# A change to a kernel

A Trainium2 kernel in raw Bass. Each change is traced through the code before it is run; then its result is given, and at the end why.

## The inputs

From the reference program:

~~~python
D_MODEL = 1024
BATCH = 1
SEQ = 512
DEPTH = 2
A_HEADS = 4
A_DK = 128
A_DV = 128
A_KD = A_HEADS * A_DK
A_WIDTH = A_HEADS * A_DV
A_CHUNK = 64
B_Q_HEADS = 8
B_KV_HEADS = 2
B_HEAD_DIM = 64
B_WIDTH = B_Q_HEADS * B_HEAD_DIM
B_KV_WIDTH = B_KV_HEADS * B_HEAD_DIM
WINDOW = 128
ROPE_DIM = B_HEAD_DIM // 4
ROPE_THETA = 500000.0
AB_IN_WIDTH = 2 * A_KD + 2 * A_WIDTH + B_WIDTH + 2 * B_KV_WIDTH
AB_OUT_WIDTH = A_WIDTH + B_WIDTH
POOL_WINDOWS = (2, 4, 8, 16)
POOL_GROUPS = 4
POOL_GROUP = D_MODEL // POOL_GROUPS
D_FF = 2816
CONV_WIDTH = 3
N_EVEN = (DEPTH + 1) // 2
N_ODD = DEPTH // 2
ALPHA = (2.0 * DEPTH) ** 0.25
BETA = (8.0 * DEPTH) ** -0.25
LN_EPS = 1e-5
RMS_EPS = 1e-6
F32 = jnp.float32
GRID_W = 64
CTX_LEN = 256
N_EVEN_2 = (DEPTH + 1) // 2
N_ODD_2 = DEPTH // 2
EPS = 1e-6
RWKV_HEAD = 64
RWKV_HEADS = (3 * D_MODEL // 4) // RWKV_HEAD
RWKV_W = RWKV_HEADS * RWKV_HEAD
LORA_W = 64
LORA_A = 64
FOUR_GROUPS = 4
FOUR_W = D_MODEL - RWKV_W
MIX_W = RWKV_W + FOUR_W
def setup_inputs(seed=0):
    out = dict(first_inputs(seed))
    for name, value in second_inputs(seed + 1).items():
        if name != "x":
            out[name + "_2"] = value
    return out
def setup_inputs(seed=0):
    import zlib
    import numpy as np
    out = dict(_drawn_inputs(seed))
    spreads = {}
    factors = {'hgrn_norm_g': 8.0,
     'attn_sinks': 8.0,
     'pool_scale': 8.0,
     'ffn_conv_b': 7.052,
     'ev_w2_2': 5.269,
     'ev_lnx_b_2': 4.407}
    for name, (base, spread) in spreads.items():
        noise = np.random.default_rng([zlib.crc32(name.encode()), seed]).standard_normal(out[name].shape)
        drawn = base * np.exp(spread * noise) if base else spread * noise
        out[name] = __import__('jax').numpy.asarray(drawn.astype(out[name].dtype))
    for name, factor in factors.items():
        out[name] = (out[name] * factor).astype(out[name].dtype)
    return out
~~~

## The kernel

This version passes the check below. Parts that the changes do not touch are left out, as marked.

~~~python
from contextlib import ExitStack
import math
import numpy as np
import concourse.bass as bass
from concourse import mybir
F32 = mybir.dt.float32
I32 = mybir.dt.int32
ALU = mybir.AluOpType
ACT = mybir.ActivationFunctionType
AX = mybir.AxisListType
P = 128
D = 1024
DT = D // P
T = 512
TC = 256
TA = T + TC
# ... lines 17 to 22 left out
AH = 4
BH, BD = 8, 64
RT = 6
# ... lines 26 to 30 left out
CH = 128
LEVELS = 7
# ... lines 33 to 37 left out
    ("norm_pre", 16), ("norm_post", 16),
    ("mu", 20), ("rw", 9 * RT),
    ("decay", 16),
]
CONSTS = [("ident", P), ("ones", P), ("eps", 5)]
FIRST_CONSTS = [
# ... lines 44 to 50 stand in the diff
    ("ax_cos", T), ("ax_sin", T), ("swap64", P), ("incl_up", P), ("strict_low", P),
]
DFT = [("c512", 4 * T), ("s512", 4 * T), ("c256", 2 * TC), ("s256", 2 * TC), ("f64", 2 * P)]
def offsets(items):
    at, out = 0, {}
# ... lines 56 to 65 left out
def constants():
    p = np.arange(P)
    t = {}
    t["ident"] = np.eye(P)
# ... lines 70 to 72 left out
    for m in range(P):
        if m % 64 < 8:
            perm[m + 8, m] = 1
        elif m % 64 < 16:
# ... lines 77 to 82 left out
    t["type4"] = (p[:, None] % 4 == np.arange(4)[None])
    t["type2"] = (p[:, None] % 2 == np.arange(2)[None])
# ... lines 85 to 87 left out
        same = p[:, None] // n == p[None] // n
        low[:, m] = same & (p[:, None] % n >= n // 2) & (p[None] % n < n // 2)
    t["up"] = low.transpose(2, 1, 0).reshape(P, -1)
    k = np.arange(256)
    rel = p[:, None] + 128 - k[None]
    t["band"] = np.where((rel >= 0) & (rel < 128), 0.0, -1e30)
    w = np.array(POOL_WINDOWS)[:, None]
    t["pool_fix"] = np.broadcast_to((w / np.minimum(np.arange(16)[None] + 1, w)).reshape(1, -1), (P, 64))
# ... lines 96 to 102 stand in the diff
    c0, c1, cr = (np.concatenate([np.asarray(t[n], np.float32) for n, _ in group], 1) for group in (CONSTS, FIRST_CONSTS, RW_CONSTS))
    q = {"swap64": t["swap64"], "incl_up": p[:, None] <= p[None], "strict_low": p[:, None] > p[None]}
    q["dist_f"] = np.maximum(p[None] - p[:, None], 0)
    q["dist_b"] = np.maximum(p[:, None] - p[None], 0)
    q["pos1"] = np.broadcast_to(p[None] + 1, (P, P))
    q["pos1r"] = np.broadcast_to(P - p[None], (P, P))
# ... lines 109 to 113 left out
    q["ax_cos"] = np.concatenate([np.cos(ang), np.cos(ang)])
    q["ax_sin"] = np.concatenate([-np.sin(ang), np.sin(ang)])
    c2 = np.concatenate([np.asarray(q[n], np.float32) for n, _ in CONSTS2], 1)
# ... lines 117 to 127 left out
PE, DVE, ACTE, POOL = "pe_done", "dve_done", "act_done", "pool_done"
# ... lines 129 to 140 left out
        self.ps = ctx.enter_context(nc.psum_tensor("ps", [P, 8, 512], F32))
# ... lines 142 to 144 left out
    def says(self, key, *event):
        self.count[key] += 1
        self.mark(key, *event)
        return self.sems[key], 1
# ... lines 149 to 152 left out
    def mark(self, key, *event):
        if event:
            assert event not in self.events, event
            self.events[event] = (key, self.count[key])
    def when(self, *event):
        key, value = self.known.get(event, (PE, 1))
        assert value > 0, event
        return self.sems[key], value
    def now(self, key):
        return self.sems[key], self.count[key]
    def at(self, name, shape, place=None):
# ... lines 164 to 177 left out
        at, size = P_AT[name]
        return self.par[:, at + a:at + a + (size - a if n is None else n)]
    def c(self, name, a=0, n=None):
        at, size = C_AT[name]
        return self.cst[:, at + a:at + a + (size - a if n is None else n)]
    def f(self, name, a=0, n=None):
        at, size = C1_AT[name]
        return self.cst1[:, at + a:at + a + (size - a if n is None else n)]
    def r(self, name, a=0, n=None):
        at, size = R_AT[name]
        return self.rwc[:, at + a:at + a + (size - a if n is None else n)]
# ... lines 189 to 196 left out
def flat_ps(k, bank, n):
    return flat(k.ps[:, bank:bank + 2, :])[:, 0:n]
# ... lines 199 to 363 left out
def rows_dve(k, st, name, gate, sq, between, bank=lambda n: n % 4):
    v, R, XA = k.nc.vector, k.R, k.XA
    for n in range(DT):
# ... lines 367 to 370 left out
        if n == 3:
            v.wait_ge(*k.now(DVE))
            v.tensor_tensor(sq[:, 0:2, :], R[:, 0:2, :], R[:, 2:4, :], ALU.add).then_inc(*k.says(DVE, st, "half"))
        if n == 4:
            v.wait_ge(*k.when(st, "half sum"))
# ... lines 376 to 382 left out
        if n == 6:
# ... lines 384 to 386 left out
            v.tensor_tensor(sq[:, 0:2, :], sq[:, 0:2, :], sq[:, 4:6, :], ALU.add).then_inc(*k.says(DVE, st, "squares added"))
# ... lines 388 to 399 left out
def rows_hook(k, st, name, sq, kt):
    pe, ones = k.nc.tensor, k.c("ones")
    def hook(n, b, kk):
        if n == 5 and kk == 0:
            pe.wait_ge(*k.when(st, "half"))
            for j in range(2):
                mm = pe.matmul(k.ps[:, C_BANK, :], ones, sq[:, j, :], start=(j == 0), stop=(j == 1))
            mm.then_inc(*k.says(PE, st, "half sum"))
        if n == DT - 1 and kk == 3 * kt // 4:
# ... lines 409 to 412 left out
            pe.wait_ge(*k.when(st, "squares added"))
# ... lines 414 to 480 left out
    bank, s = PRODUCT_AT[j]
    return k.ps[:, 4 * (n % 2) + bank, s * HALF:(s + 1) * HALF]
def left_sums_dve(k, l, n):
    v, A, S = k.nc.vector, left_blocks(k, l, n), k.LS[n % 2]
# ... lines 485 to 489 left out
    v.tensor_tensor(S[:, 2, :, :], A[0, 0], A[1, 0], ALU.subtract).then_inc(*k.says(DVE))
    settled(k, v.tensor_tensor(S[:, 0, :, :], A[1, 0], A[1, 1], ALU.add))
    settled(k, v.tensor_tensor(S[:, 1, :, :], S[:, 0, :, :], A[0, 0], ALU.subtract))
    v.tensor_tensor(S[:, 3, :, :], A[0, 1], S[:, 1, :, :], ALU.subtract).then_inc(*k.says(DVE, "left sums", l, n))
# ... lines 494 to 502 left out
def ffn_pe(k, l):
# ... lines 504 to 506 left out
    for n in range(FT):
        g = k.slab(f"w_up{l}", n)
        A, S, R = left_blocks(k, l, n), k.LS[n % 2], k.RS4
# ... lines 510 to 556 left out
def ffn_act(k, l):
# ... lines 558 to 561 left out
    for n in range(FT):
# ... lines 563 to 565 left out
        a.copy(k.P1[:, n % 2, :], product(k, n, 1)).then_inc(*k.says(ACTE, "first product", l, n))
# ... lines 567 to 607 left out
    sums = rows_hook(k, st, name, k.down_sq, FT)
# ... lines 609 to 637 left out
NCH = T // CH
# ... lines 639 to 647 left out
        mm = pe.matmul(k.ps[:, bank, :], wv[:, kk, (i % 2) * P:(i % 2 + 1) * P], k.H[:, kk, 0:T], start=(kk == 0), stop=(kk == DT - 1))
# ... lines 649 to 651 left out
def ab_tile_act(k, tile, bank):
    a = k.nc.scalar
    a.wait_ge(*k.when("ab mm", tile))
    a.copy(k.Z[:, Z_OF[tile], :], k.ps[:, bank, :]).then_inc(*k.says(ACTE, "ab kept", tile))
def window_values_pe(k, bank):
# ... lines 657 to 661 left out
    mm.then_inc(*k.says(PE, "window values mm"))
    k.mark(PE, "slab used", g)
def window_values_act(k, bank):
    a = k.nc.scalar
    a.wait_ge(*k.when("window values mm"))
# ... lines 667 to 674 left out
        mm = pe.matmul(k.ps[:, 4 + t, 0:256], k.H[:, kk, t * P:(t + 1) * P], wv[:, kk, :], start=(kk == 0), stop=(kk == DT - 1))
# ... lines 676 to 691 left out
    raw, lb, one = k.p("lb_raw"), k.lbs[:, 0, :], k.lbs[:, 1, :]
# ... lines 693 to 753 left out
def level_gaps_dve(k, m):
    v, E = k.nc.vector, k.E[m % 2]
    half = 1 << m
# ... lines 757 to 769 left out
def level_kept_dve(k, m):
    v = k.nc.vector
    v.wait_ge(*k.when("level mm", m))
    scores = k.ps[:, 0:AH, :].rearrange("p h (c t) -> p (h c) t", t=CH)
    out = k.ATT[:].rearrange("p h (c t) -> p (h c) t", t=CH)
    mask = (k.f("up", m * P, P) if m < LEVELS else k.c("ident")).unsqueeze(1).broadcast_to([P, AH * NCH, CH])
# ... lines 776 to 826 left out
        rows, bank = slice(64 * r, 64 * r + 64), 4 + 2 * r
# ... lines 828 to 831 left out
def block_turn_pe(k, b):
    pe, e0 = k.nc.tensor, key_start(b) // P
    S = k.SM[b % 2]
# ... lines 835 to 840 left out
        bank = 4 + 2 * r
# ... lines 842 to 849 left out
        rows, bank = slice(64 * r, 64 * r + 64), 4 + 2 * r
# ... lines 851 to 856 left out
def block_maximum_dve(k, b):
    v, ks = k.nc.vector, key_start(b)
    w = 256 - ks
    S = k.SM[b % 2]
# ... lines 861 to 879 left out
    S, st = k.SM[b % 2], k.stats[:, b % 2, :, :]
# ... lines 881 to 893 left out
        v.tensor_scalar(k.DG[:, g, :], k.c("ident"), den[:, g:g + 1], None, ALU.mult).then_inc(*k.says(DVE))
# ... lines 895 to 898 left out
        bank = 4 + 2 * r
# ... lines 900 to 906 left out
        rows, bank = slice(64 * r, 64 * r + 64), 4 + 2 * r
        a.wait_ge(*k.when("attention mm", b, r))
        at = T + (b % 2) * P
# ... lines 910 to 979 left out
        mm = pe.matmul(o, k.VA[:, c, h * P:(h + 1) * P], k.ATT[:, h, c * CH:(c + 1) * CH], start=True, stop=(c == 0))
# ... lines 981 to 985 left out
    at = slice(c * CH, (c + 1) * CH)
# ... lines 987 to 1017 left out
        v.tensor_tensor(k.H[:, h, 0:T], k.E[1][:, h, :], k.B[:, h, :], ALU.mult).then_inc(*k.says(DVE, "mixed", h))
def mixer1_pe(k):
    pe = k.nc.tensor
    for j, bank in enumerate((0, 1, 4, 5)):
# ... lines 1022 to 1166 left out
def ab_out_pe(k):
    pe, st = k.nc.tensor, ("norm", 0, 0)
    sums = rows_hook(k, st, "ab_out", k.sq, DT)
# ... lines 1170 to 1182 left out
    for s in range(2):
        for kk in range(4):
            if s == 0:
                pe.wait_ge(*k.when("mixed", kk))
# ... lines 1187 to 1278 left out
    mm = pe.matmul(k.ps[:, MEAN_BANK, :], ones, k.R[:, r, :], start=(n == 0), stop=(n == DT - 1))
# ... lines 1280 to 1282 left out
    mm = pe.matmul(k.ps[:, SQUARE_BANK, :], ones, k.pool_sq[:, r, :], start=(n == 0), stop=(n == DT - 1))
# ... lines 1284 to 1365 left out
    mm = pe.matmul(k.ps[:, PRE_BANK, :], k.c("ones"), (k.sq, k.sq2)[layer][:, kk, :], start=(kk == 0), stop=(kk == DT - 1))
# ... lines 1367 to 1404 left out
def out_rstd_act(k, st, parts, bank=OUT_BANK):
# ... lines 1406 to 1427 left out
        mm = k.nc.tensor.matmul(k.ps[:, 2 * (n % 2) + b, 0:tn], wv[:, kk, (n % 2) * P:(n % 2 + 1) * P], k.O[:, kk, t0:t0 + tn],
                                start=(start and kk == depth[0]), stop=(stop and kk == depth[-1]))
    return mm
def last_head_pe(k):
# ... lines 1432 to 1436 left out
    pe.wait_ge(*k.when("out added", p))
# ... lines 1438 to 1443 left out
def even_out_pe(k):
    pe, st, ones = k.nc.tensor, EVEN_POST, k.c("ones")
    pe.wait_ge(*k.when("head done", RT - 1))
    for n in range(DT):
# ... lines 1448 to 1450 left out
        for b in range(2):
            if n < 2:
                mm = even_out_part_pe(k, n, b, (RT - 1,), False, True)
            elif n == DT - 1 and b == 1:
                even_out_part_pe(k, n, b, range(5), True, False)
                pe.wait_ge(*k.when(st, "squares added", 5))
# ... lines 1457 to 1547 left out
CK = 64
NK = TA // CK
NU = 2 * NK
SLOTS = 32
# ... lines 1552 to 1562 left out
def half(h):
    return slice(64 * h, 64 * h + 64)
# ... lines 1565 to 1570 left out
def mix_dve(k, out, pc, pl, s, *event):
# ... lines 1572 to 1582 left out
    more(ol[:, :-GRID_W], pl[:, GRID_W:], 4).then_inc(*k.says(DVE, "mixed", *event))
# ... lines 1584 to 1597 left out
        mm = k.nc.tensor.matmul(k.ps[:, bank + n, 0:tn], lhsT, rhs[:, t0:t0 + tn], start=True, stop=True)
# ... lines 1599 to 1648 left out
def walk_ready_dve(k):
# ... lines 1650 to 1652 left out
    for b in range(2):
        v.tensor_copy(k.TT[:, :, 32 * b:32 * b + 1], k.r("ident64")[:, 32 * b:32 * b + 1].unsqueeze(1).broadcast_to([P, NU, 1])).then_inc(*k.says(DVE))
    v.memset(k.ZH[:], 0.0).then_inc(*k.says(DVE, "rwkv ready"))
def even_in_act(k):
    a = k.nc.scalar
    for j in range(2):
        a.wait_ge(*k.when("tile", f"FOUR{j}"))
        a.copy(k.FOUR[:, j, 0:TC], k.ps[:, 4 + 2 * j, 0:TC]).then_inc(*k.says(ACTE))
        a.copy(k.FOUR[:, j, TC:TA], k.ps[:, 5 + 2 * j, :]).then_inc(*k.says(ACTE, "four", j))
    a.wait_ge(*k.when("mixed", "WL"))
# ... lines 1663 to 1674 left out
    at, n = F_AT[name]
# ... lines 1676 to 1706 left out
def channel_dft_act(k):
    a = k.nc.scalar
    for t in range(TA // P):
        a.wait_ge(*k.when("channel dft", t))
        a.copy(k.PQ[:, t, :, :], k.ps[:, t % 2, :].rearrange("p (a n) -> p a n", a=2)).then_inc(*k.says(ACTE, "channel dft kept", t))
def time_dft_act(k):
    act = k.nc.scalar
    for a in range(2):
        for b, (c, s, t0, tn, u0) in enumerate(FPARTS):
            act.wait_ge(*k.when("time dft", a, b))
            act.copy(k.O[:, RT + a, t0:t0 + tn], k.ps[:, b, 0:tn]).then_inc(*k.says(ACTE, "fourier", a, b))
def lora_bank(q, what, d):
    if q == 0:
        return {"decay": (0, 6), "rate": (2, 0)}[what][d]
    return {"decay": (2, 4), "rate": (6, 0)}[what][d]
def lora_free_pe(k, q, what, d):
    pe = k.nc.tensor
    if q == 0:
# ... lines 1725 to 1731 stand in the diff
        pe.wait_ge(*k.when("bonus", q - 1))
    elif q > 1:
        pe.wait_ge(*k.when("head centred", q - 2))
def lora_pe(k, q):
    k.nc.tensor.wait_ge(*k.when("w2a2", q))
    for j, (what, src) in enumerate((("decay", k.WL), ("rate", k.AL))):
        for d in range(2):
            lora_free_pe(k, q, what, d)
            wide_mm(k, lora_bank(q, what, d), k.ws[half(d), j, :], src[half(d), :], what + " mm", q, d)
def lora_act(k, q):
    a = k.nc.scalar
    for what, to_of, name, w in (("decay", k.LW, "decay sigmoid", 0), ("rate", k.A, "rate", 2)):
        for d in range(2):
            a.wait_ge(*k.when(what + " mm", q, d))
            if q:
                a.wait_ge(*k.when("end of operands", q - 1))
                a.wait_ge(*k.when("by token mm", q - 1, 5))
            for to, at in TOKENS[d]:
                ins = a.activation(to_of[:, d, to], flat_ps(k, lora_bank(q, what, d), TA)[:, at], ACT.Sigmoid, bias=rw(k, q, w + d))
# ... lines 1751 to 1777 left out
    key_squares_pe(k, q)
    pe.wait_ge(*k.when("rate", q, 0))
    tile_pe(k, f"v{q}", 6)
def last_tiles_pe(k):
    pe = k.nc.tensor
# ... lines 1783 to 1789 stand in the diff
    F, LW, AR, G = k.F[:, d, :], k.LW[:, d, :], k.AR[q % 2][:, d, :, :, :], k.GS[:, d, :]
    v.wait_ge(*k.when("decay sigmoid", q, d))
    if q:
        v.wait_ge(*k.when("by token mm", q - 1, 5))
    settled(k, v.tensor_tensor_scan(F, k.r("scan64"), LW, 0.0, ALU.mult, ALU.add))
    mid, end = by_chunk(F)[:, :, 31:32], by_chunk(F)[:, :, CK - 1:CK]
    v.tensor_tensor(G.unsqueeze(2), end, mid, ALU.subtract).then_inc(*k.says(DVE))
    settled(k, v.tensor_tensor(AR[:, :, 1, :], by_chunk(F), mid.broadcast_to([P, NK, CK]), ALU.subtract))
    v.tensor_tensor(G[:, 0:NK - 1].unsqueeze(2), G[:, 0:NK - 1].unsqueeze(2), mid[:, 1:NK, :], ALU.add).then_inc(*k.says(DVE))
    v.tensor_tensor(AR[:, :, 0, :], AR[:, :, 1, :], by_chunk(LW), ALU.subtract).then_inc(*k.says(DVE, "decay sums", q, d))
def decays_act(k, q, d):
    a, AR = k.nc.scalar, k.AR[q % 2][:, d, :, :, :]
    a.wait_ge(*k.when("decay sums", q, d))
    a.activation(k.EC[:, q % 2, d, :], k.GS[:, d, :], ACT.Exp, scale=-DECAY).then_inc(*k.says(ACTE))
    a.activation(by_chunk(k.LW[:, d, :]), AR[:, :, 1, :], ACT.Exp, scale=DECAY).then_inc(*k.says(ACTE))
    a.activation(AR[:, :, 0, :], AR[:, :, 0, :], ACT.Exp, scale=-DECAY).then_inc(*k.says(ACTE))
    settled_act(k, a.activation(AR[:, :, 1, :], AR[:, :, 1, :], ACT.Exp, scale=-DECAY), "decays", q, d)
def mix_keys_dve(k, q):
# ... lines 1808 to 1811 left out
    v.tensor_scalar(k.KK[:], k.SRC[1], rw(k, q, 4), None, ALU.mult).then_inc(*k.says(DVE, "keys scaled", q))
# ... lines 1813 to 1818 left out
def key_squares_pe(k, q):
    pe = k.nc.tensor
    pe.wait_ge(*k.when("key square", q))
    pe.wait_ge(*k.when("mixed", "k", q))
    wide_mm(k, 2, k.r("blk64"), k.KS, "key squares mm", q)
def key_square_act(k, q):
    a = k.nc.scalar
    a.wait_ge(*k.when("keys scaled", q))
# ... lines 1827 to 1829 left out
def key_floor_act(k, q):
    a = k.nc.scalar
    a.wait_ge(*k.when("key squares mm", q))
    a.activation(k.KS[:], flat_ps(k, 2, TA), ACT.Relu, bias=k.c("eps", 3, 1)).then_inc(*k.says(ACTE, "key squares", q))
# ... lines 1834 to 1838 left out
def both_norms_act(k, q):
# ... lines 1840 to 1842 left out
    a.activation(k.SQ[:], flat_ps(k, 0, TA), ACT.Ln, bias=k.c("eps", 2, 1), scale=1.0 / 64).then_inc(*k.says(ACTE, "head variance read", p))
# ... lines 1844 to 1847 left out
def operands_dve(k, q):
    v = k.nc.vector
    KK, KS, r, k0 = k.KK, k.KS, k.SRC[0], k.SRC[1]
    for d in range(2):
        F, A = k.F[:, d, :], k.A[:, d, :]
        v.wait_ge(*k.when("rate", q, d))
        v.wait_ge(*k.when("decays", q, d))
        settled(k, v.tensor_scalar(F, A, rw(k, q, 5), k.KA1[:, q:q + 1], ALU.mult, ALU.add))
        for to, at in TOKENS[d]:
            v.tensor_tensor(F[:, to], F[:, to], k0[:, at], ALU.mult).then_inc(*k.says(DVE))
    v.wait_ge(*k.when("key norm", q))
    settled(k, v.tensor_tensor(KK[:], KK[:], KS[:], ALU.mult))
    for to, at in TOKENS[1]:
        v.tensor_tensor(KS[:, at], k.F[:, 0, at], k.F[:, 1, to], ALU.add).then_inc(*k.says(DVE))
    v.wait_ge(*k.now(DVE))
    for d in range(2):
        F, A, LW, AR = k.F[:, d, :], k.A[:, d, :], k.LW[:, d, :], k.AR[q % 2][:, d, :, :, :]
        for to, at in TOKENS[d]:
            v.scalar_tensor_tensor(A[:, to], A[:, to], -1.0, KK[:, at], ALU.mult, ALU.mult).then_inc(*k.says(DVE))
        v.tensor_tensor(F, F, LW, ALU.mult).then_inc(*k.says(DVE))
        v.wait_ge(*k.now(DVE))
        v.tensor_tensor(A, A, LW, ALU.mult).then_inc(*k.says(DVE))
        for to, at in TOKENS[d]:
            cs = slice(to.start // CK, to.stop // CK)
            v.tensor_tensor(AR[:, cs, 0, :], AR[:, cs, 0, :], by_chunk(KK[:, at]), ALU.mult).then_inc(*k.says(DVE))
            v.tensor_tensor(AR[:, cs, 1, :], AR[:, cs, 1, :], by_chunk(r[:, at]), ALU.mult).then_inc(*k.says(DVE))
        k.mark(DVE, "operands", q, d)
# ... lines 1875 to 1962 stand in the diff
            q = quarter(h, b)
            a.copy(lanes[q, u0:u1, :], k.SC[q, u0:u1, 0, 32 * b + 1:32 * b + 32]).then_inc(*k.says(ACTE, "gathered", p, n, h, b))
    k.mark(ACTE, "gathered", p, n)
def inverse_turn_dve(k, p):
    v = k.nc.vector
# ... lines 1968 to 1970 left out
def inverse_head_dve(k, p):
# ... lines 1972 to 1974 left out
    for i in range(1, 16):
        tmp = k.tmp[:, 0:2 * i * i].rearrange("p (b c j) -> p b c j", b=2, c=i)
        row = N2[:, :, 32 * i:33 * i].unsqueeze(2).broadcast_to([P, 2, i, i])
        settled(k, v.tensor_tensor(tmp, row, square[:, :, 0:i, 0:i], ALU.mult))
        settled(k, v.tensor_reduce(square[:, :, 0:i, i], tmp, AX.X, ALU.add))
def inverse_tail_dve(k, p):
# ... lines 1981 to 1984 left out
        row = k.XN[:, 32 * i:33 * i].unsqueeze(1).broadcast_to([P, 16, i])
        settled(k, v.tensor_tensor(tmp, row, below[:, 0:16, 0:i], ALU.mult))
        settled(k, v.tensor_reduce(below[:, 0:16, i], tmp, AX.X, ALU.add))
    v.transpose(k.GT[:].rearrange("p (i s) -> p i s", s=SLOTS), k.XT[:, 0:1024].rearrange("p (c i) -> p i c", i=32)[:, 1:32, :])\
        .then_inc(*k.says(DVE, "inverse turned", p))
    for h in range(2):
        q = quarter(h, 0)
        v.transpose(k.TC[q, :], k.XT[q, 0:1024]).then_inc(*k.says(DVE, "inverse back", p, h))
def spread_act(k, p):
# ... lines 1994 to 1996 left out
    a.wait_ge(*k.when("inverse turned", p))
    lanes = k.GT[:].rearrange("p (t s) -> p s t", s=SLOTS)
    for h in range(2):
        for b in range(2):
            q = quarter(h, b)
            a.copy(k.TT[q, :, 32 * b + 1:32 * b + 32], lanes[q, 0:NU, :]).then_inc(*k.says(ACTE, "spread", p, h, b))
    k.mark(ACTE, "spread", p)
def combine_pe(k, p):
    pe = k.nc.tensor
    back = k.TC[:].rearrange("p (c s) -> p c s", s=SLOTS)
    pe.wait_ge(*k.when("inverse back", p, 1))
    pe.wait_ge(*(k.when("head variance read", p - 1) if p else k.when("four gate", 1)))
    for u in range(NU):
        for h in range(2):
            mm = pe.matmul(k.ps[half(h), u // 16, (u % 16) * 32:(u % 16 + 1) * 32], k.SC[half(h), u, 0, :], back[half(h), :, u], start=True, stop=True)
        if u == 15:
            mm.then_inc(*k.says(PE, "half product", p, 0))
    mm.then_inc(*k.says(PE, "half product", p, 1))
    pe.wait_ge(*k.when("spread", p))
    pe.wait_ge(*(k.when("key squares", p + 1) if p + 1 < RT else k.when("head gate", p)))
    for u in range(NU):
        if u % 15 == 0:
            pe.wait_ge(*k.when("half product kept", p, u // 15))
        for h in range(2):
            mm = pe.matmul(k.ps[half(h), 2 + u // 16, (u % 16) * 32:(u % 16 + 1) * 32],
                           k.ZH[half(h), 32 * u:32 * u + 64], k.TT[half(h), u, 32:64], start=True, stop=True)
# ... lines 2023 to 2025 left out
def combine_act(k, p):
    a = k.nc.scalar
    for n, (u0, un) in enumerate(((0, 16), (16, 8))):
        a.wait_ge(*k.when("half product", p, n))
        for h in range(2):
            q = quarter(h, 1)
            ins = a.copy(k.ZH[q, 32 * u0:32 * (u0 + un)], k.ps[q, n, 0:32 * un])
            ins.then_inc(*k.says(ACTE, "half product kept", p, n, h))
        k.mark(ACTE, "half product kept", p, n)
    for n, (u0, un) in enumerate(((0, 16), (16, 8))):
        a.wait_ge(*k.when("corner", p, n))
        for h in range(2):
            q = quarter(h, 0)
            ins = a.copy(k.TT[q, u0:u0 + un, 32:64], k.ps[q, 2 + n, 0:32 * un].rearrange("p (u t) -> p u t", t=32))
            ins.then_inc(*k.says(ACTE, "corner kept", p, n, h))
        k.mark(ACTE, "corner kept", p, n)
# ... lines 2042 to 2076 stand in the diff
                pe.wait_ge(*k.when("state", p, d, c))
                for h in range(2):
# ... lines 2079 to 2095 stand in the diff
                    mm = pe.matmul(k.ps[half(h), chain_bank(d, c, "state"), CK:2 * CK], k.TOK[half(h), NK * d + c, 1, :], k.SC[half(h), NK * d + c, 0, :],
# ... lines 2097 to 2109 stand in the diff
def walk_act(k, p):
    a = k.nc.scalar
    for c in range(NK):
        for d in range(2):
            a.wait_ge(*k.when("rhs", p, d, c))
            a.copy(k.PB[:, d, :], k.ps[:, chain_bank(d, c, "rhs"), 0:CK]).then_inc(*k.says(ACTE, "rhs kept", p, d, c))
        for d in range(2):
            a.wait_ge(*k.when("solved", p, d, c))
            a.copy(k.SC[:, NK * d + c, 0, :], k.ps[:, chain_bank(d, c, "solved"), 2 * CK:3 * CK]).then_inc(*k.says(ACTE, "solved kept", p, d, c))
        for d in range(2):
            if c + 1 < NK:
                a.wait_ge(*k.when("state mm", p, d, c + 1))
                a.mul(k.SC[:, NK * d + c, 2, :], k.ps[:, chain_bank(d, c, "state"), CK:2 * CK], k.EC[:, p % 2, d, c:c + 1])\
                    .then_inc(*k.says(ACTE, "state", p, d, c + 1))
def out_added_dve(k, p):
    v, O = k.nc.vector, k.O[:, p, :]
    v.wait_ge(*k.when("chunk out", p, 0, NK - 1))
    settled(k, v.tensor_tensor(O, O, flat_ps(k, 4, TA), ALU.add))
    v.wait_ge(*k.when("chunk out", p, 1, NK - 1))
    for to, at in TOKENS[1]:
        ins = v.tensor_tensor(O[:, at], O[:, at], flat_ps(k, 6, TA)[:, to], ALU.add)
        ins.then_inc(*k.says(DVE, "out added", p, to.start))
    k.mark(DVE, "out added", p)
def head_mean_pe(k, p):
# ... lines 2134 to 2140 stand in the diff
    v.wait_ge(*k.when("head mean", p))
    v.scalar_tensor_tensor(O, flat_ps(k, 4 if p == RT - 1 else 0, TA), -1.0 / 64, O, ALU.mult, ALU.add).then_inc(*k.says(DVE, "head centred", p))
def head_square_act(k, p):
    a = k.nc.scalar
    a.wait_ge(*k.when("head centred", p))
    a.wait_ge(*(k.when("head done", p - 1) if p else k.when("fourier gated", 1)))
    a.activation(k.SQ[:], k.O[:, p, :], ACT.Square).then_inc(*k.says(ACTE, "head squares", p))
def head_gate_act(k, p):
    a, bank, to = k.nc.scalar, 2 if p == RT - 1 else 0, gate_home(k, p)
# ... lines 2150 to 2152 left out
    else:
        a.wait_ge(*k.when("end of operands", p))
# ... lines 2155 to 2311 left out
def axial_dve(k, what, X, t0, j):
# ... lines 2313 to 2318 left out
    v.tensor_tensor(x, x, rot, ALU.add).then_inc(*k.says(DVE, *what, "turned", j))
# ... lines 2320 to 2388 left out
        mm = pe.matmul(k.ps[:, 3 + 4 * (u % 2), 0:256], k.H[:, kk, t * P:(t + 1) * P], wv[:, kk, :], start=(kk == 0), stop=(kk == DT - 1))
# ... lines 2390 to 2392 left out
def value_unit_act(k, u):
    a, s, t = k.nc.scalar, u // NC, u % NC
    a.wait_ge(*k.when("value unit", u))
    a.copy(k.V[:, t, s * 256:(s + 1) * 256], k.ps[:, 3 + 4 * (u % 2), 0:256]).then_inc(*k.says(ACTE, "value kept", u))
def c2(k, name, a=0, n=None):
    at, size = C2_AT[name]
# ... lines 2399 to 2433 left out
        b.bank = 4 * n
# ... lines 2435 to 2444 left out
def retention_scores_pe(k, h):
# ... lines 2446 to 2449 left out
    pe.wait_ge(*k.when("od", "k", "turned", RH - 1))
    for c in range(NC):
        mm = pe.transpose(k.ps[:, b.bank + c // 4, (c % 4) * P:(c % 4 + 1) * P], k.Kr[:, h, c * P:(c + 1) * P], k.c("ident"))
    mm.then_inc(*k.says(PE, "keys turned", h))
    for c in range(NL):
        mm = pe.matmul(k.ps[:, b.bank + 2, c * P:(c + 1) * P], k.Kr[:, h, TC + c * P:TC + (c + 1) * P], k.Q[:, h, c * P:(c + 1) * P], start=True, stop=True)
    mm.then_inc(*k.says(PE, "retention scores", h))
def retention_scores_dve(k, h):
    v, b = k.nc.vector, k.heads[h % 2]
    ps = flat_ps(k, b.bank, TA).rearrange("p (c t) -> p c t", t=P)
    if h == 1:
        v.wait_ge(*k.when("latents out", 1))
    v.wait_ge(*k.when("keys turned", h))
# ... lines 2463 to 2468 left out
    v.wait_ge(*k.when("retention scores", h))
    v.tensor_tensor(b.ATT[:], k.ps[:, b.bank + 2, :].rearrange("p (c t) -> p c t", c=NL), k.DD[:, h, :].unsqueeze(1).broadcast_to([P, NL, P]), ALU.mult).then_inc(*k.says(DVE))
    for d in range(2):
        v.tensor_tensor(b.QX[:, d, :].rearrange("p (c t) -> p c t", t=CH), k.Q[:, h, :].rearrange("p (c t) -> p c t", t=CH),
                        k.XI[:, d, h, :].unsqueeze(1).broadcast_to([P, NL, P]), ALU.mult).then_inc(*k.says(DVE))
def retention_states_pe(k, h):
    pe, b = k.nc.tensor, k.heads[h % 2]
    pe.wait_ge(*k.when("keys decayed", h))
# ... lines 2477 to 2500 left out
        mm = pe.matmul(o, b.R[:, 1, NL - 1 - c, :], b.QX[:, 1, a], start=False, stop=True)
# ... lines 2502 to 2578 left out
def odd_out_pe(k):
# ... lines 2580 to 2594 left out
    for n in range(3, DT):
# ... lines 2596 to 2599 left out
        for kk in range(DT):
            if n == DT - 1 and kk == 5:
                pe.wait_ge(*k.when(st, "squares added", 5))
# ... lines 2603 to 2610 left out
def lay_memory(k):
# ... lines 2612 to 2622 left out
    k.VT = k.at("V64", [P, 2, NK, CK], ring + NSLOT * SLOT2)
# ... lines 2624 to 2643 left out
    k.S = k.at("S", [P, NCH - 1, AH, P])
# ... lines 2645 to 2665 left out
    k.AR = [k.at("AR0", [P, 2, NK, 2, CK]), k.at("AR1", [P, 2, NK, 2, CK], xa)]
# ... lines 2667 to 2677 left out
    k.LW, k.A = k.at("LW", [P, 2, TA]), k.at("A", [P, 2, TA])
    k.F, k.KK, k.KS = k.at("F", [P, 2, TA]), k.at("KK", [P, TA]), k.at("KS", [P, TA])
    keys, lanes = k.at("keys", [P, TA]), k.top
    rv = k.at("queries_values", [P, 2, TA])
    k.SRC = [rv[:, 0, :], keys[:], rv[:, 1, :]]
# ... lines 2683 to 2685 left out
    k.SC = k.at("SC", [P, NU, 4, CK])
    k.TOK = k.at("TOK", [P, NU, 2, CK])
# ... lines 2688 to 2696 left out
    k.Kr, values = k.at("Kr", [P, RH, TA]), k.top
# ... lines 2698 to 2830 left out
def slabs(w, cols, tiles=2):
# ... lines 2832 to 2905 left out
~~~

## The check

Each version is built for the chip and then run in the instruction-level simulator with its race detector on. The run must end, and the outputs must be finite and agree with the reference within bounds. A version can fail by a data race, a semaphore race, a deadlock, NaN or inf, wrong values, a read of memory that it has not written, or a refusal by the build. The simulator fills memory that was never written with NaN and refuses most reads of bytes that still belong to an earlier tile.

## Change 1, to the kernel above

~~~diff
--- before.py
+++ after.py
@@ -44,7 +44,7 @@
     ("rope_perm", P), ("inv_freq", 1), ("rope_sign", 1), ("up", LEVELS * P), ("band", 256), ("pool_fix", 4 * 16), ("scan_reset", T),
 ]
 RW_CONSTS = [
-    ("blk64", P), ("type4", 4), ("type2", 2), ("scan64", TA), ("mask256", 256), ("ident64", 64), ("flip64", 64),
+    ("blk64", P), ("type4", 4), ("type2", 2), ("scan64", TA), ("mask128", 128), ("ident64", 64), ("flip64", 64),
 ]
 CONSTS2 = [
     ("dist_f", P), ("dist_b", P), ("pos1", P), ("pos1r", P), ("zpos", 2),
@@ -96,7 +96,7 @@
     t["scan_reset"] = np.broadcast_to((np.arange(T) % CH != 0)[None], (P, T))
     t["scan64"] = np.broadcast_to((np.arange(TA) % 64 != 0)[None], (P, TA))
     s, t64 = p[:, None] % 64, np.arange(64)[None]
-    t["mask256"] = np.concatenate([s < t64, s <= t64, s < t64, s <= t64], 1)
+    t["mask128"] = np.concatenate([s < t64, s <= t64], 1)
     t["ident64"] = s == t64
     t["flip64"] = s == 63 - t64
     t["eps"] = np.broadcast_to(np.array([[LN_EPS, EPS, GN_EPS, -1e-24, 1e-24]]), (P, 5))
@@ -1725,7 +1725,7 @@
         pe.wait_ge(*{("decay", 0): k.when("tanh"), ("decay", 1): k.when("four", 1),
                      ("rate", 0): k.when("mixed", "AL"), ("rate", 1): k.when("decay sigmoid", 0, 0)}[what, d])
     elif (what, d) == ("decay", 0):
-        pe.wait_ge(*k.when("masked", q - 1, 1, 5))
+        pe.wait_ge(*k.when("masked", q - 1, 1, 2))
     elif (what, d) == ("decay", 1):
         pe.wait_ge(*k.when("by token", q - 1, 5))
     elif (what, d) == ("rate", 0):
@@ -1783,7 +1783,7 @@
     pe.wait_ge(*k.when("head centred", RT - 2))
     tile_pe(k, f"g{RT - 2}", 0)
     head_variance_pe(k, RT - 2)
-    pe.wait_ge(*k.when("masked", RT - 1, 1, 5))
+    pe.wait_ge(*k.when("masked", RT - 1, 1, 2))
     tile_pe(k, f"g{RT - 1}", 2)
 def decay_sums_dve(k, q, d):
     v = k.nc.vector
@@ -1875,88 +1875,118 @@
     k.mark(DVE, "end of operands", q)
 def bonus_products_dve(k, q):
     k.nc.vector.scalar_tensor_tensor(k.KS[:], k.SRC[0], rw(k, q, 6), k.KS[:], ALU.mult, ALU.mult).then_inc(*k.says(DVE, "bonus products", q))
+def scores_group_pe(k, q, d, i):
+    pe, n = k.nc.tensor, 3 * d + i
+    if n >= 2:
+        pe.wait_ge(*k.when("masked", q, (n - 2) // 3, (n - 2) % 3))
+    for j in range(4):
+        c = 4 * i + j
+        at = slice(c * CK, (c + 1) * CK)
+        for bank, keys, side in ((2 * (n % 2), k.A, 0), (2 * (n % 2) + 1, k.F, 1)):
+            for h in range(2):
+                rhs = k.AR[q % 2][half(h), d, c, :, :].rearrange("p a t -> p (a t)")
+                mm = pe.matmul(k.ps[half(h ^ side), bank, j * 128:(j + 1) * 128], keys[half(h), d, at], rhs, start=True, stop=True)
+    mm.then_inc(*k.says(PE, "scores", q, d, i))
+def token_pe(k, u, a):
+    pe, ident = k.nc.tensor, k.r("ident64")
+    d, c = divmod(u, NK)
+    at = slice(c * CK, (c + 1) * CK)
+    for h in range(2):
+        if a:
+            mm = pe.matmul(k.ps[half(h), 5, (u % 8) * CK:(u % 8 + 1) * CK], k.A[half(h), d, at], ident[half(h), :], start=True, stop=True)
+        else:
+            mm = pe.matmul(k.ps[half(1 - h), 4, (u % 8) * CK:(u % 8 + 1) * CK], k.F[half(h), d, at], ident[half(h), :], start=True, stop=True)
+    return mm
+def value_turned_pe(k, c):
+    for h in range(2):
+        mm = k.nc.tensor.matmul(k.ps[half(1 - h), 6 + c // 8, (c % 8) * CK:(c % 8 + 1) * CK], k.SRC[2][half(h), c * CK:(c + 1) * CK],
+                                k.r("ident64")[half(h), :], start=True, stop=True)
+    return mm
+def value_flipped_pe(k, c):
+    other = 3 - c if c < 4 else 15 - c
+    for h in range(2):
+        mm = k.nc.tensor.matmul(k.ps[half(h), 6 + c // 8, (c % 8) * CK:(c % 8 + 1) * CK], k.r("flip64")[half(h), :], k.VT[half(h), 0, other, :],
+                                start=True, stop=True)
+    return mm
 def scores_pe(k, q):
-    pe, ident = k.nc.tensor, k.r("ident64")
-    val = k.SRC[2]
+    pe = k.nc.tensor
     if q == 0:
         pe.wait_ge(*k.when("fourier", 1, 1))
         pe.wait_ge(*k.when("key squares", 0))
-    for d in range(2):
-        pe.wait_ge(*k.when("operands", q, d))
-        for i in range(NK // 2):
-            n = 6 * d + i
-            if n >= 4:
-                pe.wait_ge(*k.when("masked", q, (n - 4) // 6, (n - 4) % 6))
-            for j in range(2):
-                c = 2 * i + j
-                at = slice(c * CK, (c + 1) * CK)
-                for h in range(2):
-                    rhs = k.AR[q % 2][half(h), d, c, :, :].rearrange("p a t -> p (a t)")
-                    pe.matmul(k.ps[half(h), n % 4, j * 256:j * 256 + 128], k.A[half(h), d, at], rhs, start=True, stop=True)
-                for h in range(2):
-                    rhs = k.AR[q % 2][half(h), d, c, :, :].rearrange("p a t -> p (a t)")
-                    mm = pe.matmul(k.ps[half(h), n % 4, j * 256 + 128:j * 256 + 256], k.F[half(h), d, at], rhs, start=True, stop=True)
-            mm.then_inc(*k.says(PE, "scores", q, d, i))
-        if d == 1:
+    pe.wait_ge(*k.when("operands", q, 0))
+    scores_group_pe(k, q, 0, 0)
+    scores_group_pe(k, q, 0, 1)
+    pe.wait_ge(*(k.when("out added", q - 1) if q else k.when("mixed", "v", q)))
+    for c in range(NK):
+        turned = value_turned_pe(k, c)
+        if c < 8:
+            mm = token_pe(k, c, 1)
+        if c == 7:
+            mm.then_inc(*k.says(PE, "by token mm", q, 0))
+    turned.then_inc(*k.says(PE, "values turned", q))
+    scores_group_pe(k, q, 0, 2)
+    pe.wait_ge(*k.when("values", q))
+    for c in range(NK):
+        flipped = value_flipped_pe(k, c)
+        if c < 8:
+            mm = token_pe(k, c, 0)
+        if c == 7:
+            mm.then_inc(*k.says(PE, "by token mm", q, 1))
+    flipped.then_inc(*k.says(PE, "values flipped", q))
+    pe.wait_ge(*k.when("operands", q, 1))
+    scores_group_pe(k, q, 1, 0)
+    scores_group_pe(k, q, 1, 1)
+    for g in range(1, 3):
+        pe.wait_ge(*k.when("by token", q, 2 * g - 1))
+        for u in range(8 * g, 8 * g + 8):
+            kept = token_pe(k, u, 1)
+            mm = token_pe(k, u, 0)
+        kept.then_inc(*k.says(PE, "by token mm", q, 2 * g))
+        mm.then_inc(*k.says(PE, "by token mm", q, 2 * g + 1))
+        if g == 1:
+            scores_group_pe(k, q, 1, 2)
             pe.wait_ge(*k.when("values back", q))
             pe.wait_ge(*k.when("bonus products", q))
             wide_mm(k, 6, k.r("blk64"), k.KS, "bonus mm", q)
-        if d == 0:
-            pe.wait_ge(*(k.when("out added", q - 1) if q else k.when("mixed", "v", q)))
-            for c in range(NK):
-                for h in range(2):
-                    mm = pe.matmul(k.ps[half(h), 6 + c // 8, (c % 8) * CK:(c % 8 + 1) * CK], val[half(h), c * CK:(c + 1) * CK], ident[half(h), :], start=True, stop=True)
-            mm.then_inc(*k.says(PE, "values turned", q))
-        for g in range(3 * d, 3 * d + 3):
-            if g >= 2:
-                pe.wait_ge(*k.when("by token", q, g - 2))
-            for j in range(4):
-                c = (4 * g + j) % NK
-                at = slice(c * CK, (c + 1) * CK)
-                for h in range(2):
-                    pe.matmul(k.ps[half(h), 4 + g % 2, j * 128:j * 128 + 64], k.F[half(h), d, at], ident[half(h), :], start=True, stop=True)
-                for h in range(2):
-                    mm = pe.matmul(k.ps[half(h), 4 + g % 2, j * 128 + 64:j * 128 + 128], k.A[half(h), d, at], ident[half(h), :], start=True, stop=True)
-            mm.then_inc(*k.says(PE, "by token mm", q, g))
-        if d == 0:
-            pe.wait_ge(*k.when("values", q))
-            for c in range(NK):
-                other = 3 - c if c < 4 else 15 - c
-                for h in range(2):
-                    mm = pe.matmul(k.ps[half(h), 6 + c // 8, (c % 8) * CK:(c % 8 + 1) * CK], k.r("flip64")[half(h), :], k.VT[half(h), 0, other, :], start=True, stop=True)
-            mm.then_inc(*k.says(PE, "values flipped", q))
 def masks_dve(k, q, d):
     v = k.nc.vector
-    mask = k.r("mask256").rearrange("p (a t) -> p a t", a=4).unsqueeze(1).broadcast_to([P, 2, 4, CK])
-    for i in range(NK // 2):
-        n, u = 6 * d + i, NK * d + 2 * i
+    mask = k.r("mask128").rearrange("p (a t) -> p a t", a=2).unsqueeze(1).broadcast_to([P, 4, 2, CK])
+    for i in range(3):
+        n, u = 3 * d + i, NK * d + 4 * i
         v.wait_ge(*k.when("scores", q, d, i))
-        v.tensor_tensor(k.SC[:, u:u + 2, :, :], k.ps[:, n % 4, :].rearrange("p (u a t) -> p u a t", u=2, a=4), mask, ALU.mult)\
+        v.tensor_tensor(k.SC[:, u:u + 4, 0:2, :], k.ps[:, 2 * (n % 2), :].rearrange("p (u a t) -> p u a t", u=4, a=2), mask, ALU.mult)\
+            .then_inc(*k.says(DVE, "masked keys", q, d, i))
+        v.tensor_tensor(k.SC[:, u:u + 4, 2:4, :], k.ps[:, 2 * (n % 2) + 1, :].rearrange("p (u a t) -> p u a t", u=4, a=2), mask, ALU.mult)\
             .then_inc(*k.says(DVE, "masked", q, d, i))
 def bonus_dve(k, q):
     v = k.nc.vector
     v.wait_ge(*k.when("bonus mm", q))
     v.tensor_tensor(k.O[:, q, :], flat_ps(k, 6, TA), k.SRC[2], ALU.mult).then_inc(*k.says(DVE, "bonus", q))
-GATHERS = ((0, 5, 0, 12), (1, 3, 12, 20), (1, 5, 20, 24))
+GATHERS = ((0, 2, 0, 12), (1, 1, 12, 20), (1, 2, 20, 24))
+def token_act(k, q, g):
+    a, u = k.nc.scalar, 8 * (g // 2)
+    a.wait_ge(*k.when("by token mm", q, g))
+    a.copy(k.TOK[:, u:u + 8, 1 - g % 2, :], k.ps[:, 5 - g % 2, :].rearrange("p (u i) -> p u i", u=8)).then_inc(*k.says(ACTE, "by token", q, g))
 def scores_act(k, q):
     a = k.nc.scalar
     a.wait_ge(*k.when("values turned", q))
     a.copy(k.VT[:, 0, :, :].rearrange("p c i -> p (c i)"), flat_ps(k, 6, TA)).then_inc(*k.says(ACTE, "values", q))
-    for g in range(6):
-        a.wait_ge(*k.when("by token mm", q, g))
-        a.copy(k.TOK[:, 4 * g:4 * g + 4, :, :].rearrange("p u a i -> p (u a i)"), k.ps[:, 4 + g % 2, :]).then_inc(*k.says(ACTE, "by token", q, g))
-        if g == 2:
-            a.wait_ge(*k.when("values flipped", q))
-            a.copy(k.VT[:, 1, :, :].rearrange("p c i -> p (c i)"), flat_ps(k, 6, TA)).then_inc(*k.says(ACTE, "values back", q))
-            gather_act(k, q, 0)
-        elif g == 4:
-            gather_act(k, q, 1)
+    token_act(k, q, 0)
+    token_act(k, q, 1)
+    a.wait_ge(*k.when("values flipped", q))
+    a.copy(k.VT[:, 1, :, :].rearrange("p c i -> p (c i)"), flat_ps(k, 6, TA)).then_inc(*k.says(ACTE, "values back", q))
+    gather_act(k, q, 0)
+    token_act(k, q, 2)
+    token_act(k, q, 3)
+    gather_act(k, q, 1)
+    token_act(k, q, 4)
+    token_act(k, q, 5)
     gather_act(k, q, 2)
 def gather_act(k, p, n):
     a, (d, i, u0, u1) = k.nc.scalar, GATHERS[n]
     if p == 0 and n == 0:
         a.wait_ge(*k.when("lanes cleared"))
-    a.wait_ge(*k.when("masked", p, d, i))
+    a.wait_ge(*k.when("masked keys", p, d, i))
     lanes = k.GT[:].rearrange("p (t s) -> p s t", s=SLOTS)
     for h in range(2):
         for b in range(2):
@@ -2042,35 +2072,39 @@
 def chain_bank(d, c, what):
     x = c % 2
     return 2 * d + {"rhs": x, "solved": 1 - x, "state": x}[what]
+def chunk_ps(k, h, d, c):
+    return k.ps[half(h), 4 + 2 * d + c // 8, (c % 8) * CK:(c % 8 + 1) * CK]
+def out_values_pe(k, p, d, c):
+    for h in range(2):
+        k.nc.tensor.matmul(chunk_ps(k, h, d, c), k.VT[half(1 - h), d, c, :], k.SC[half(1 - h), NK * d + c, 3, :], start=True, stop=False)
 def out_pe(k, p, d, c):
     pe, u = k.nc.tensor, NK * d + c
-    for h in range(2):
-        o = k.ps[half(h), 4 + 2 * d + c // 8, (c % 8) * CK:(c % 8 + 1) * CK]
-        pe.matmul(o, k.VT[half(h), d, c, :], k.SC[half(h), u, 3, :], start=True, stop=False)
     if c:
         for h in range(2):
-            o = k.ps[half(h), 4 + 2 * d + c // 8, (c % 8) * CK:(c % 8 + 1) * CK]
-            pe.matmul(o, k.SC[half(h), u - 1, 2, :], k.AR[p % 2][half(h), d, c, 1, :], start=False, stop=False)
+            pe.matmul(chunk_ps(k, h, d, c), k.SC[half(h), u - 1, 2, :], k.AR[p % 2][half(h), d, c, 1, :], start=False, stop=False)
     for h in range(2):
-        o = k.ps[half(h), 4 + 2 * d + c // 8, (c % 8) * CK:(c % 8 + 1) * CK]
-        mm = pe.matmul(o, k.SC[half(h), u, 0, :], k.SC[half(h), u, 1, :], start=False, stop=True)
+        mm = pe.matmul(chunk_ps(k, h, d, c), k.SC[half(h), u, 0, :], k.SC[half(h), u, 1, :], start=False, stop=True)
     mm.then_inc(*k.says(PE, "chunk out", p, d, c))
-def walk_inputs_pe(k, p, d, c):
-    pe, ident = k.nc.tensor, k.r("ident64")
+def rhs_values_pe(k, d, c):
     for h in range(2):
-        pe.matmul(k.ps[half(h), chain_bank(d, c, "state"), CK:2 * CK], k.TOK[half(h), NK * d + c, 0, :], k.VT[half(h), d, c, :], start=True, stop=False)
-    if c:
-        for h in range(2):
-            pe.matmul(k.ps[half(h), chain_bank(d, c, "state"), CK:2 * CK], ident[half(h), :], k.SC[half(h), NK * d + c - 1, 2, :], start=False, stop=False)
+        mm = k.nc.tensor.matmul(k.ps[half(h), chain_bank(d, c, "rhs"), 0:CK], k.SC[half(1 - h), NK * d + c, 2, :], k.VT[half(1 - h), d, c, :],
+                                start=True, stop=(c == 0))
+    return mm
+def state_values_pe(k, d, c):
+    for h in range(2):
+        k.nc.tensor.matmul(k.ps[half(h), chain_bank(d, c, "state"), CK:2 * CK], k.TOK[half(1 - h), NK * d + c, 0, :], k.VT[half(1 - h), d, c, :],
+                           start=True, stop=False)
+def state_kept_pe(k, d, c):
+    for h in range(2):
+        k.nc.tensor.matmul(k.ps[half(h), chain_bank(d, c, "state"), CK:2 * CK], k.r("ident64")[half(h), :], k.SC[half(h), NK * d + c - 1, 2, :],
+                           start=False, stop=False)
 def walk_pe(k, p):
     pe = k.nc.tensor
     pe.wait_ge(*k.when("corner kept", p, 1))
     pe.wait_ge(*k.when("values back", p))
     pe.wait_ge(*k.when("by token", p, 5))
     for d in range(2):
-        for h in range(2):
-            mm = pe.matmul(k.ps[half(h), chain_bank(d, 0, "rhs"), 0:CK], k.SC[half(h), NK * d, 2, :], k.VT[half(h), d, 0, :], start=True, stop=True)
-        mm.then_inc(*k.says(PE, "rhs", p, d, 0))
+        rhs_values_pe(k, d, 0).then_inc(*k.says(PE, "rhs", p, d, 0))
     for c in range(NK):
         if c:
             for d in range(2):
@@ -2079,17 +2113,32 @@
                     mm = pe.matmul(k.ps[half(h), chain_bank(d, c, "rhs"), 0:CK], k.AR[p % 2][half(h), d, c, 0, :], k.SC[half(h), NK * d + c - 1, 2, :],
                                    start=False, stop=True)
                 mm.then_inc(*k.says(PE, "rhs", p, d, c))
-            if c == 1 and p + 1 < RT:
+        if c == 1:
+            if p + 1 < RT:
                 pe.wait_ge(*k.when("mixed", "r", p + 1))
+            out_values_pe(k, p, 0, 0)
+        elif c:
             out_pe(k, p, 0, c - 1)
         for d in range(2):
             pe.wait_ge(*k.when("rhs kept", p, d, c))
             for h in range(2):
                 mm = pe.matmul(k.ps[half(h), chain_bank(d, c, "solved"), 2 * CK:3 * CK], k.TT[half(h), NK * d + c, :], k.PB[half(h), d, :], start=True, stop=True)
             mm.then_inc(*k.says(PE, "solved", p, d, c))
+        if c == 1:
+            out_pe(k, p, 0, 0)
         if c + 1 < NK:
             for d in range(2):
-                walk_inputs_pe(k, p, d, c)
+                state_values_pe(k, d, c)
+        if c:
+            out_values_pe(k, p, 0, c)
+        if c == 1:
+            if p + 1 < RT:
+                pe.wait_ge(*k.when("mixed", "v", p + 1))
+            out_values_pe(k, p, 1, 0)
+        if c + 1 < NK:
+            for d in range(2):
+                if c:
+                    state_kept_pe(k, d, c)
             for d in range(2):
                 pe.wait_ge(*k.when("solved kept", p, d, c))
                 for h in range(2):
@@ -2097,13 +2146,12 @@
                                    start=False, stop=True)
                 mm.then_inc(*k.says(PE, "state mm", p, d, c + 1))
         if c:
-            if c == 1 and p + 1 < RT:
-                pe.wait_ge(*k.when("mixed", "v", p + 1))
             out_pe(k, p, 1, c - 1)
         if c + 1 < NK:
             for d in range(2):
-                for h in range(2):
-                    pe.matmul(k.ps[half(h), chain_bank(d, c + 1, "rhs"), 0:CK], k.SC[half(h), NK * d + c + 1, 2, :], k.VT[half(h), d, c + 1, :], start=True, stop=False)
+                rhs_values_pe(k, d, c + 1)
+        if c:
+            out_values_pe(k, p, 1, c)
     for d in range(2):
         pe.wait_ge(*k.when("solved kept", p, d, NK - 1))
         out_pe(k, p, d, NK - 1)
@@ -2134,7 +2182,7 @@
     pe = k.nc.tensor
     pe.wait_ge(*k.when("out added", p))
     if p + 1 < RT:
-        pe.wait_ge(*k.when("masked", p + 1, 1, 5))
+        pe.wait_ge(*k.when("masked", p + 1, 1, 2))
     wide_mm(k, 0, k.r("blk64"), k.O[:, p, :], "head mean", p)
 def head_centred_dve(k, p):
     v, O = k.nc.vector, k.O[:, p, :]
~~~

### Trace

1. The hunks in order.
- `RW_CONSTS` and `constants`: `mask256` becomes `mask128`, two 64-wide masks.
- `lora_free_pe`, `last_tiles_pe`, `head_mean_pe`: "masked" index 5 becomes 2.
- `scores_group_pe`: four chunks a group, A-scores in bank `2*(n%2)`, F-scores in the next bank at `half(h ^ 1)`.
- `token_pe`, `value_turned_pe`, `value_flipped_pe`, `scores_pe`: A tokens in bank 5, F tokens in bank 4 (crossed), values crossed in banks 6, 7.
- `masks_dve`: two products a group, new event "masked keys".
- `GATHERS`, `token_act`, `scores_act`, `gather_act`: new indices and order.
- Walk: `out_values_pe`, `rhs_values_pe`, `state_values_pe`, `state_kept_pe` split out and reordered.

2. Masks and names. The old mask was (<, <=, <, <=) over `SC` slots 0 to 3; the new one applies (<, <=) to `0:2` and to `2:4`, the same pattern. The view u=4, a=2, t=64 gives 512 columns, one bank. "masked" exists for i = 0 to 2, and the three renamed waits take (1, 2), the last group. `GATHERS` (0,2) covers u 0:12, (1,1) covers 12:20, (1,2) covers 20:24; "masked keys" follows the write of slot 0, which `gather_act` reads.

3. Score banks. n = 0 to 5 uses banks 0/1, 2/3, 0/1, 2/3, 0/1, 2/3. Group n waits "masked" of n-2: n=2 waits (0,0), n=3 waits (0,1), n=5 waits (1,0). That event sits on the second product, which reads the odd bank; the Trainium skill, "PSUM — Partial Sum Buffer", states the VectorE queue is strict FIFO, and both products increment `DVE`, so the count covers both reads. Groups 0 and 1 start after "operands" (q,0) on banks 0 to 3; the old code filled n = 0 to 3 into those four banks behind that same wait.

4. Token banks. Bank 5 is written for u 0 to 7, event g=0; bank 4 next, event g=1. `token_act` g=0 reads bank `5 - 0` into `TOK[..., 1]` (A), g=1 reads bank 4 into slot 0 (F), the old slot order. Before u 8 to 15 the PE waits "by token" 1, which follows 0 on `ACTE`; before u 16 to 23 it waits 3, which follows 2. Event 2g fires one matmul pair before the last write to bank 4, but its reader touches bank 5 only. u 12 to 15 have d=1, and `when("operands", q, 1)` precedes the loop. The first writes to banks 5 and 4 stand behind "out added" q-1, whose reader takes `flat_ps(k, 4, TA)`.

5. Increment order. In the first c loop "by token mm" 0 is attached at c=7, and `turned` at c=11 later; counts rise in issue order. In the g loop `kept` precedes `mm`. The Trainium skill, "TensorE: Matmul & The Clock Gate", states matmuls start and end in program order, so each count names one instruction.

6. Can the waits cycle? ACT order: values, token 0, token 1, values back, gather 0, tokens 2, 3, gather 1, tokens 4, 5, gather 2. PE issues "values turned", group (0,2), waits "values", issues token event 1 and "values flipped", groups (1,0), (1,1), waits "by token" 1, and so on. Gather 1 needs scores (1,1), issued before tokens 2, 3. Gather 2 needs (1,2), issued at g=1. PE's wait on "masked" (0,0) comes before it waits "operands" (q,1); the DVE program order is left out, and the old loop had this dependence at n=4 too. `wide_mm` on banks 6, 7 waits "values back". The printed waits form no cycle.

7. Crossed halves. Head h's F-scores, F tokens and turned values land at `half(1-h)`. The flip reads and writes one half, so `VT[:,1]` stays crossed. In the walk, `SC[half(1-h), u, 3]`, `SC[half(1-h), u, 2]` and `TOK[half(1-h), u, 0]` pair with `VT[half(1-h)]` and write to `half(h)`: head h's data in each. The state in slot 2 is written uncrossed and read at `half(h)`. `ident[half(h)]` matches the input rows. Both operands start on one partition, and outputs start at 0 or 64, legal tile positions.

8. Overwrite of `SC` slot 2. `a.mul` writes `SC[:, NK*d+c, 2]` after "state mm" (d, c+1); its earlier reader `rhs_values_pe(k, d, c)` was issued in trip c-1. Ordered by matmul order.

9. Written-bits in chain banks. Trip c, x = c%2: rhs and state share bank 2d+x, solved takes the other. The state group starts after "rhs kept" (d,c), so the rhs group is closed and read. `rhs_values_pe(c+1)` starts in the solved bank after "solved kept" (d,c); its second part comes in trip c+1 before any other start there. State start, kept and last part have no start in that bank between them.

10. Written-bits in out banks, d=0 (bank 4, then 5). Trip 1: values(0,0) start, `out_pe(0,0)` closes, values(0,1) start. Trip 2: `out_pe(0,1)` closes, values(0,2) start. Trip 11: `out_pe(0,10)`, values(0,11); the tail closes 11. For d=1 (banks 6, 7): trip 1 values(1,0), `out_pe(1,0)`, values(1,1); trip c closes c-1, then starts c. One open group per bank throughout. `out_pe(0,0)` reads the solved `SC[.., 0, 0]`, awaited in trip 0. The "mixed" r and v waits still precede the first writes to banks 4 and 6.

11. Row tiles. The Trainium skill, "PSUM — Partial Sum Buffer", warns that two matmuls from different row tiles into one bank and quadrant collide. An accumulation now mixes row tile 1-h and row tile h into `half(h)`; are such matmuls neighbours?
- Scores: each bank half is fed by one row tile; tokens and turned values likewise. The flip into 6, 7 follows a wait on "values".
- Out bank 4, trip 1: values(0,0), then waits on "rhs kept", then `out_pe(0,0)`, four state matmuls in banks 1, 3, then values(0,1).
- Bank 6, trip 1: values(1,0), state parts with waits, `out_pe(1,0)`, four rhs matmuls, values(1,1).
- State, trip 2: `state_values_pe` d=1 in bank 2, two matmuls to bank 4, `state_kept_pe` d=0 in bank 0, then bank 2: four between. For d=0 also four.
- State, trip 0: state values in bank 0, then the wait "solved kept" (0,0). That wait orders the earlier solved matmul only; bank 0 has two matmuls between, bank 2 has two and a second wait.
- Trip 11: no state or rhs block, so after the solved matmuls the stream is values(0,11) in bank 5, `out_pe(1,10)` in bank 7, values(1,11) in bank 7. `out_pe(1,10)` ends with h=0 (rows 0:64 to `half(0)`), then h=1 (rows 64:128 to `half(1)`). `out_values_pe(k, p, 1, 11)` follows at once: h=0 has rows 64:128 to `half(0)`, bank `4+2+11//8` = 7, then rows 0:64 to `half(1)`, bank 7.

12. Following trip 11. `rhs_values_pe` sits under `if c + 1 < NK`, so the spacer of the other trips is missing, and no wait stands there. Quadrants 0 and 1 of bank 7 get row tile 0 and, two instructions later, row tile 64; quadrants 2 and 3 likewise in reverse. The first matmul of values(1,11) shares its row tile with the one before it; that one may start alongside the row tile 0 matmul, equal in length. The second, row tile 0 to `half(1)`, comes two after row tile 64 to `half(1)`... corrected: the sequence is (r0,h0), (r64,h1), (r64,h0), (r0,h1), so the fourth follows the first and may start only a few nanoseconds from the end of the second. Same-row serialisation of matmuls is not stated. No semaphore separates them.

13. Weighing. Values, counts, written-bits and waits close. The open place is bank 7 in trip 11, where different row tiles write one bank and quadrant with one matmul between and no wait. In places elsewhere too the separation is by spacing only. Each conflicting pair has a matmul between that occupies the later one's rows, (r64,h1) before (r64,h0), which keeps the pair apart when a row tile streams one matmul at a time; the starts and ends in program order support that. The forecast is a pass, with this access the riskiest and the h order in `out_values_pe` the line that closes it; a bank conflict is the failure if not.

Verdict before the run: it passes the check (chance of passing: 62 in 100).

### Result

The version failed with a data race.

~~~text
PsumBankConflict: PSUM bank conflict (core 0): PE WRITE(ps) and the earlier PE WRITE(ps) both use PSUM bank 0, partitions 0-31, and nothing orders them: the earlier instruction is PE instruction #2879 and engine PE is only synchronized with PE instructions through #2876. PSUM collision: two Tensor Engine matmuls from different row tiles (stationary operands at SBUF partitions 64 and 0, tiling mode 64x64) write the same PSUM bank quadrant (partitions 0-63 and 0-63) without ordering. The PE array runs different row tiles of one tiling mode concurrently; on trn2 this is NRT error 1004 (PSUM_COLLISION) at 4 or more fp32 columns per matmul and silently wrong sums at 1-2 columns.
Prior Instruction I-3720 :  PE Matmult out=[dt.float32@ps_set+64:[[4096, 64], [1, 64]]] in=[dt.float32@V64_59_set+98304:[[1536, 64], [1, 64]], dt.float32@TOK_131_set+196608:[[3072, 64], [1, 64]]] start_tensor_calc=True stop_tensor_calc=False tile_size=(64, 64) tile_position=(64, 0) 
Current Instruction I-3725 :  PE Matmult wait:S[act_done]>=459 out=[dt.float32@ps_set+64:[[4096, 64], [1, 64]]] in=[dt.float32@SC_130_set:[[6144, 64], [1, 64]], dt.float32@TOK_131_set+64:[[3072, 64], [1, 64]]] start_tensor_calc=False stop_tensor_calc=True tile_size=(64, 64) tile_position=(0, 0) 
~~~

## Trying a fix

The prior write is `state_values_pe(k, 0, 0)` at h=0: `TOK` rows 64 up into bank 0, partitions 0-63. The current one is the state matmul of `SC` slot 0 from rows 0 up, same quadrants. Its wait, "solved kept", covers PE only through #2876, the d=0 solved matmul; #2879 was issued later. The new `half(1 - h)` operands set this off; step 11 saw the pair but accepted spacing as order. The same slip stands at `state_kept_pe`, between `rhs_values_pe` and the next rhs matmul, and both ways between `out_values_pe` and `out_pe`. A wait or an explicit drain must separate every change of row tile. Moving each crossed block ahead of a matmul whose kept result is already awaited supplies that in the loop; only the last chunk needs two PE waits.

~~~diff
--- before.py
+++ after.py
@@ -2077,5 +2077,6 @@
 def out_values_pe(k, p, d, c):
     for h in range(2):
-        k.nc.tensor.matmul(chunk_ps(k, h, d, c), k.VT[half(1 - h), d, c, :], k.SC[half(1 - h), NK * d + c, 3, :], start=True, stop=False)
+        mm = k.nc.tensor.matmul(chunk_ps(k, h, d, c), k.VT[half(1 - h), d, c, :], k.SC[half(1 - h), NK * d + c, 3, :], start=True, stop=False)
+    return mm
 def out_pe(k, p, d, c):
     pe, u = k.nc.tensor, NK * d + c
@@ -2117,42 +2118,35 @@
             if p + 1 < RT:
                 pe.wait_ge(*k.when("mixed", "r", p + 1))
-            out_values_pe(k, p, 0, 0)
-        elif c:
-            out_pe(k, p, 0, c - 1)
+                pe.wait_ge(*k.when("mixed", "v", p + 1))
+        if c:
+            for d in range(2):
+                out_values_pe(k, p, d, c - 1)
         for d in range(2):
             pe.wait_ge(*k.when("rhs kept", p, d, c))
+            if c + 1 < NK:
+                state_values_pe(k, d, c)
             for h in range(2):
                 mm = pe.matmul(k.ps[half(h), chain_bank(d, c, "solved"), 2 * CK:3 * CK], k.TT[half(h), NK * d + c, :], k.PB[half(h), d, :], start=True, stop=True)
             mm.then_inc(*k.says(PE, "solved", p, d, c))
-        if c == 1:
-            out_pe(k, p, 0, 0)
         if c + 1 < NK:
             for d in range(2):
-                state_values_pe(k, d, c)
-        if c:
-            out_values_pe(k, p, 0, c)
-        if c == 1:
-            if p + 1 < RT:
-                pe.wait_ge(*k.when("mixed", "v", p + 1))
-            out_values_pe(k, p, 1, 0)
-        if c + 1 < NK:
-            for d in range(2):
+                pe.wait_ge(*k.when("solved kept", p, d, c))
                 if c:
+                    out_pe(k, p, d, c - 1)
                     state_kept_pe(k, d, c)
-            for d in range(2):
-                pe.wait_ge(*k.when("solved kept", p, d, c))
+                rhs_values_pe(k, d, c + 1)
                 for h in range(2):
                     mm = pe.matmul(k.ps[half(h), chain_bank(d, c, "state"), CK:2 * CK], k.TOK[half(h), NK * d + c, 1, :], k.SC[half(h), NK * d + c, 0, :],
                                    start=False, stop=True)
                 mm.then_inc(*k.says(PE, "state mm", p, d, c + 1))
-        if c:
-            out_pe(k, p, 1, c - 1)
-        if c + 1 < NK:
-            for d in range(2):
-                rhs_values_pe(k, d, c + 1)
-        if c:
-            out_values_pe(k, p, 1, c)
     for d in range(2):
         pe.wait_ge(*k.when("solved kept", p, d, NK - 1))
+        out_pe(k, p, d, NK - 2)
+    pe.wait_ge(*k.now(PE))
+    for d in range(2):
+        mm = out_values_pe(k, p, d, NK - 1)
+    mm.then_inc(*k.says(PE))
+    pe.wait_ge(*k.now(PE))
+    for d in range(2):
         out_pe(k, p, d, NK - 1)
 def walk_act(k, p):
~~~

State values now precede "solved", rhs values and `out_pe` precede "state mm", and out values precede "solved", so the existing kept waits cover every change of row tile; two PE waits close the last chunk. One group stays open per bank. The new risks are the earlier "mixed" v wait, which could cycle only through left-out code, one extra PE count per walk, and an unseen conflict elsewhere that this early stop hid. A pass is likely. Chance of passing: 82 in 100.

The patched version passed the check.

The run confirms that the patched order satisfies the race detector with correct outputs; it was not run on a chip. The patch cures the fault and keeps the crossed operands. No values matmul now stands between a trip's last "solved" matmul and its first "solved kept" wait, and "mixed" v is awaited earlier. "Both ways" is too broad: for chunks 1 to 10, waits already ordered `out_values_pe` before `out_pe`. "Every change of row tile" is too broad as well: it holds only within one tiling mode and within one bank and quadrant. In the patched loop `state_values_pe` and the "solved" matmuls after it differ in row tile but write different banks, and need no wait between them. No hunk ran alone.

## Why change 1 failed

The Trainium skill, "PSUM — Partial Sum Buffer", gives the rule: different row tiles may not write one bank at the same time, and software must synchronise them. In the passing kernel `walk_inputs_pe` read `half(h)` throughout, so one row tile fed each half and queue order sufficed. An overlap on a chip gives error 1004 at these 64 columns; whether this pair overlaps in time is not run.

The trace in hindsight. Step 11 reached the pair: "That wait orders the earlier solved matmul only; bank 0 has two matmuls between". It left the item there with no closing line.

Step 13 admitted "the separation is by spacing only", then passed on the condition "when a row tile streams one matmul at a time", which step 12 had left unproven. In-order starts and in-order ends do not place a later start after an earlier end. The page cited in step 11 asks for synchronisation, and the wait between `state_values_pe` and the closing matmul led back only to a "solved" matmul issued before the values; in the patched version the values are issued before that "solved" matmul, so the same wait covers them.

Step 13 also ranked trip 11 as "the open place", though trip 0 runs first and is equally unordered. Its sentence "Each conflicting pair has a matmul between that occupies the later one's rows" fails even in trip 11: by the sequence in step 12, only (r64,h0) lies between (r64,h1) and (r0,h1), and it does not use the later one's rows.

To carry over. When a change makes matmuls from different row tiles of one tiling mode write the same PSUM bank and quadrant, as with operands crossed to `half(1 - h)`, find for each change of row tile an explicit drain or a wait whose chain leads back to an increment on the earlier matmul or on a later matmul. Matmuls in between do not count as ordering.
